# A change to a kernel

A Trainium2 kernel in raw Bass. Each change is traced through the code before it is run; then its result is given, and at the end why.

## The inputs

From the reference program:

~~~python
D_MODEL = 1024
BATCH = 1
SEQ = 1024
DEPTH = 1
DEC_BATCH = 8
DEC_SEQ = 1
PAST_LEN = 2048
PAGE_SIZE = 128
HEAD_DIM = 64
GLA_HEADS = 4
GLA_LOWRANK = 16
GLA_TAU = 16.0
GLA_CHUNK = 64
NSA_HEADS = 8
NSA_KV_HEADS = 2
NSA_GROUP = NSA_HEADS // NSA_KV_HEADS
CMP_BLOCK = 32
CMP_STRIDE = 16
CMP_HIDDEN = 64
SEL_BLOCK = 64
SEL_RATIO = SEL_BLOCK // CMP_STRIDE
SEL_TOPK = 16
WINDOW = 512
NSA_QBLOCK = 128
FORCE_SCORE = 1.0e4
MLSTM_HEADS = 4
MLSTM_CHUNK = 64
CONV_WIDTH = 4
D_FF = 4 * D_MODEL
EPS = 1e-6
GLA_W = GLA_HEADS * HEAD_DIM
NSA_W = NSA_HEADS * HEAD_DIM
KV_W = NSA_KV_HEADS * HEAD_DIM
MLSTM_W = MLSTM_HEADS * HEAD_DIM
MIX_W = GLA_W + NSA_W + MLSTM_W
IN_SPLITS = (GLA_W, GLA_W, GLA_W, GLA_W, GLA_LOWRANK,
             NSA_W, KV_W, KV_W, KV_W, KV_W, KV_W, KV_W, 3 * NSA_HEADS,
             MLSTM_W, MLSTM_W, MLSTM_HEADS, MLSTM_HEADS, MLSTM_W)
IN_W = sum(IN_SPLITS)
kernel_name = 'hybrid_gla_nsa_mlstm_step'
~~~

The reference program's inputs, by name, type and shape:

~~~text
x_prompt: float32 [1, 1024, 1024]
x_sample: float32 [8, 1, 1024]
cache_nsa_kv: float32 [1, 160, 128, 4, 2, 64]
cache_nsa_win: float32 [1, 8, 512, 2, 2, 64]
state_gla: float32 [1, 8, 4, 64, 64]
state_mlstm_c: float32 [1, 8, 4, 64, 64]
state_mlstm_n: float32 [1, 8, 4, 64]
state_mlstm_m: float32 [1, 8, 4]
state_mlstm_conv: float32 [1, 8, 3, 256]
page_table: int32 [8, 16]
norm1_g: float32 [1, 1024]
w_in: float32 [1, 1024, 3120]
gla_a_w: float32 [1, 16, 256]
gla_a_b: float32 [1, 256]
gla_norm_g: float32 [1, 64]
nsa_qk_g: float32 [1, 4, 64]
nsa_gate_b: float32 [1, 24]
cmp_pe: float32 [1, 2, 32, 64]
cmp_w1: float32 [1, 2, 32, 64, 64]
cmp_b1: float32 [1, 2, 64]
cmp_w2: float32 [1, 2, 64, 64]
cmp_b2: float32 [1, 2, 64]
ml_conv_w: float32 [1, 4, 256]
ml_conv_b: float32 [1, 256]
ml_wq: float32 [1, 4, 64, 64]
ml_wk: float32 [1, 4, 64, 64]
ml_gate_b: float32 [1, 2, 4]
ml_norm_g: float32 [1, 64]
ml_skip: float32 [1, 256]
w_out: float32 [1, 1024, 1024]
norm2_g: float32 [1, 1024]
w_up: float32 [1, 1024, 4096]
w_down: float32 [1, 4096, 1024]
~~~

## The kernel

This version passes the check below. Parts that the changes do not touch are left out, as marked.

~~~python
import math
import concourse.bass as bass
from concourse import mybir
from contextlib import ExitStack
F32 = mybir.dt.float32
F32R = mybir.dt.float32r
U32 = mybir.dt.uint32
I32 = mybir.dt.int32
ACT = mybir.ActivationFunctionType
ALU = mybir.AluOpType
AX = mybir.AxisListType
ds = bass.ds
P = 128
D = 1024
T = 1024
NS = 8
TT = T + NS
NT = 3
TC = TT // NT
KD = D // P
TQ = T // P
# ... lines 22 to 28 left out
def semaphores(nc, ctx, stage, also=()):
    held = list(also)
    def give_back():
        nc.clear_and_free_semaphores(held)
        nc.all_engine_barrier()
    ctx.callback(give_back)
    def sem(name):
        held.append(nc.alloc_semaphore(f"{stage}_{name}"))
        return held[-1]
    return sem
# ... lines 39 to 43 left out
        last = nc.tensor.matmul(out, wL, mH, start=False, stop=stop and k == n - 1)
    return last
GQ, GK, GV, GR, GA = 0, 256, 512, 768, 1024
NQ, NG, MU, MV, MI, MF, MO = 1040, 2320, 2344, 2600, 2856, 2860, 2864
# ... lines 48 to 50 left out
NB = T // 16 - 1
# ... lines 52 to 54 left out
COLUMNS = (None, MU, MU + P, GQ, GQ + P, NQ + 4 * P, NQ + 5 * P, NQ + 7 * P, NQ + 9 * P, NQ + 6 * P, NQ + 8 * P,
# ... lines 56 to 58 left out
def project_and_prepare(nc, io, keep):
    x_p = io["x_prompt"].rearrange("b t d -> (b t) d")
    x_s = io["x_sample"].rearrange("b t d -> (b t) d")
    w_in = io["w_in"].rearrange("l d n -> (l d) n").rearrange("(k p) n -> p k n", p=P)
    xTd = io["xT"].rearrange("(k p) t -> p k t", p=P)
    zT, zS = io["zT"], io["zS"]
# ... lines 65 to 71 left out
    whole = lambda s: seq(s, 2) + 1
    ring = lambda s: 0 if s == 0 else (s - 2) % 4
    cols = [slice(third * TC, (third + 1) * TC) for third in range(NT)]
    with ExitStack() as ctx:
        sb = lambda n, s, d=F32: ctx.enter_context(nc.sbuf_tensor(n, s, d))
        sem = semaphores(nc, ctx, "project")
# ... lines 78 to 81 left out
        zb = sb("zb", [P, 4, TT])
# ... lines 83 to 92 left out
        A, B, C, V, E = (hold[:, at:at + n] for at, n in ((HOLD_A, 6912), (HOLD_B, 2080), (HOLD_C, 2048), (HOLD_D, 4096), (HOLD_E, 4128)))
# ... lines 94 to 107 left out
        w1 = V[:, :].rearrange("p (s a r b e) -> p s a r b e", s=2, a=2, r=8, b=2)
        qk_at = [V[:, n * T:(n + 1) * T] for n in (0, 2, 0, 1)] + [qt[:, n, 0:T] for n in range(2)]
        Z = [ctx.enter_context(nc.psum_tensor(f"pz{i}", [P, 512], F32)) for i in range(3)]
        L = [ctx.enter_context(nc.psum_tensor(f"pl{i}", [P, 512], F32)) for i in range(3)]
# ... lines 112 to 118 left out
        z_done, z_copied, z_stored, gates_stored = sem("z_done"), sem("z_copied"), [sem(f"z_stored{i}") for i in range(4)], sem("gates_stored")
# ... lines 120 to 131 left out
        q_stored = [sem(f"q_stored{n}") for n in range(6)]
        w1_stored, qk_high, qk_low = sem("w1_stored"), sem("qk_high"), sem("qk_low")
        qk_low_at = lambda n: V[:, (2 * n + 1) * T:(2 * n + 2) * T] if n < 2 else zb[:, ring(n + 9), 0:T]
        RAW0 = 16 * len(GATES)
        SMALL = 16 * 14
        with nc.Block() as block:
# ... lines 138 to 166 left out
            def _(sp):
                def load_weights(s):
                    sp.wait_ge(wL_ready, s)
                    sp.dma_start(raw[:, :, :], w_in[:, :, COLUMNS[s]:COLUMNS[s] + P]).then_inc(raw_in, 16)
                def store_x(t):
                    n = P if t < TQ else NS
                    sp.wait_ge(xt_copied, 2 * t + 2)
# ... lines 174 to 185 stand in the diff
                sp.wait_ge(set_ready, 1)
                for at, n, to in GATES:
                    sp.dma_start(raw[:, :, to:to + n], w_in[:, :, at:at + n]).then_inc(raw_in, 16)
                for t in range(3, TQ + 1):
                    n, src = (P, x_p[t * P:(t + 1) * P, :]) if t < TQ else (NS, x_s[:, :])
                    sp.wait_ge(xt_done, t - 2)
                    sp.wait_ge(ss_ready, t - 2)
                    sp.dma_start(xin[0:n, t % 3, :], src).then_inc(x_in[t % 3], 16)
# ... lines 194 to 269 left out
                for s in range(19, 25):
# ... lines 271 to 276 left out
                    if s == 22:
                        sp.wait_ge(n_copied, 35)
                        sp.dma_start(zS[:, GV:GV + 256], zsb[:, 0:256]).then_inc(zs_stored, 16)
# ... lines 280 to 288 stand in the diff
                pe.wait_ge(const_ready, 3)
# ... lines 290 to 305 left out
                def product(s, third):
# ... lines 307 to 313 left out
                    split_product(nc, Z[n % 3][:, 0:TC], [(winH[:, s % 2, k, :], winL[:, s % 2, k, :]) for k in range(KD)],
                                  [(hH[:, k, cols[third]], hL[:, k, cols[third]]) for k in range(KD)]).then_inc(z_done, 1)
# ... lines 316 to 517 left out
            def _(act):
# ... lines 519 to 543 left out
                def high_weights(s):
                    act.wait_ge(raw_in, RAW0 + 16 * s)
                    if s >= 2:
                        act.wait_ge(z_done, whole(s - 2))
# ... lines 548 to 554 stand in the diff
                    for third in range(NT):
                        act.wait_ge(la_done, hp * NT + third + 1)
                        nc.scalar.activation(t1[:, cols[third]], L[third][:, 0:TC], ACT.Abs, bias=ab[:, hp:hp + 1]).then_inc(ls_abs, 1)
# ... lines 558 to 564 left out
                def first_out(b, dst, col):
                    nc.scalar.activation(dst[:, 0:4, col:col + P], taken(b)[:, :].rearrange("p (i d) -> p i d", i=4), ACT.Copy).then_inc(n_copied, 1)
                def rest_out(b, dst, col, decoded):
# ... lines 568 to 574 left out
                def mlstm_out(idx):
                    for third in range(NT):
                        act.wait_ge(mqk_done, idx * NT + third + 1)
                        nc.scalar.activation(mqk[:, idx, cols[third]], L[third][:, 0:TC], ACT.Copy,
                                             scale=1.0 if idx < 2 else HD ** -0.5).then_inc(mqk_copied, 1)
# ... lines 580 to 584 left out
                def square(n, s):
# ... lines 586 to 588 left out
                    nc.scalar.activation(qt[:, n % 2, :], zb[:, ring(s), :], ACT.Square).then_inc(sq_ready, 1)
                def high_qk(n):
                    act.wait_ge(qn_ready, n + 1)
# ... lines 592 to 598 stand in the diff
                        act.wait_ge(ssq_done, 3 * n + third + 1)
                        nc.scalar.activation(qt[:, n % 2, cols[third]], L[third][:, 0:TC], ACT.Sqrt,
# ... lines 601 to 616 left out
                act.dma_start(zT[MI:MI + 4, :], zb[64:68, 0, :]).then_inc(gates_stored, 16)
                act.dma_start(zT[MF:MF + 4, :], zb[96:100, 0, :]).then_inc(gates_stored, 16)
                high_weights(3)
                act.wait_ge(small_in, SMALL)
                nc.scalar.activation(ngs, zb[32:56, 0, :], ACT.Sigmoid, bias=ngb[:, :]).then_inc(gates_ready, 1)
# ... lines 622 to 670 left out
                kv = L[2][0:64, 0:2 * NB].rearrange("p (h n) -> p h n", h=2)
# ... lines 672 to 717 left out
                high_weights(17)
# ... lines 719 to 725 stand in the diff
                    high_weights(s)
                    if n == 0:
# ... lines 728 to 734 stand in the diff
                    high_weights(s)
# ... lines 736 to 740 left out
            def _(dve):
# ... lines 742 to 749 left out
                def gained(t):
# ... lines 751 to 754 left out
                    nc.vector.tensor_tensor(hc[:, t % 2, :, 0:n], xTr[t % 7][:, :, 0:n],
                                            g1[:, :].unsqueeze(2).broadcast_to([P, KD, n]), ALU.mult).then_inc(hc_ready, 1)
# ... lines 757 to 766 left out
                def scale_z(s, third):
# ... lines 768 to 771 left out
                    dst = um[:, s - 1, 3 + third * TC:3 + (third + 1) * TC] if s in (1, 2) else zb[:, ring(s), cols[third]]
# ... lines 773 to 960 left out
                normal(1, 10, 2)
# ... lines 962 to 973 stand in the diff
                    scale_z(s, 1)
                    normal(s - 11, s - 2, 1)
                    scale_z(s, 2)
                    low_weights(s + 2)
# ... lines 978 to 984 stand in the diff
                        dve.wait_ge(z_stored[ring(s)], 32)
# ... lines 986 to 992 left out
FULL, WIN, CMP = 1, 2, 0
FIRST_TILE = lambda i, branch: 0 if branch == FULL else max(0, i - 4)
TILES = lambda i, branch: i + 1 if branch == FULL else min(i + 1, 5)
HEAD_TILES = TQ + 5
TILE_ORDER = [(i, kv) for i in range(TQ) for kv in range(2)]
# ... lines 998 to 1004 stand in the diff
        self.units, self.tile_units, self.tile_at = [], [0], []
        self.steps, self.step_at, self.bank, self.freed = [], [0], [], []
        self.groups, self.tile_end = [], []
        self.step_of, self.pm_at = {}, {}
        last_user = [-1] * 4
        ring = 0
        for t, (i, kv) in enumerate(TILE_ORDER):
            for heads in ((0, 1), (2, 3)):
                u = len(self.units)
                self.units.append((i, kv, heads))
                self.tile_at.append(t)
                steps = [(u, CMP, (0, 1, 2, 3))] if heads[0] == 0 else []
# ... lines 1017 to 1019 left out
                for step in steps:
# ... lines 1021 to 1030 left out
                    ring = (ring + wide) % 4
# ... lines 1032 to 1039 left out
        at = 0
# ... lines 1041 to 1046 left out
        wanted, after = [0] * len(self.steps), float(len(self.groups))
# ... lines 1048 to 1052 left out
        for s, (u, branch, heads) in enumerate(self.steps):
# ... lines 1054 to 1074 left out
    def scores_of_block(self, i):
        last = max(t for t, tile in enumerate(TILE_ORDER) if tile[0] == i)
        return self.step_at[self.tile_units[last + 1]]
# ... lines 1078 to 1082 left out
NPAGE = 16
DEC_LOADS = 6 + 4 * NS + NPAGE
def load_decode(sp, io, at, loaded):
    q2, ksn, kwn, v_new, gates, gbias, pages = (at[k] for k in ("q2", "ksn", "kwn", "v_new", "gates", "gbias", "pages"))
    for p in range(NPAGE):
        sp.dma_start(pages[p * 8:p * 8 + 8, :], io["page_table"][:, p:p + 1].rearrange("s a -> a s").broadcast_to([8, NS])).then_inc(loaded, 16)
    for h in range(2):
        rows = slice(h * 64, h * 64 + 64)
        sp.dma_start(q2[rows, :, :], io["qkT"][h * 256:h * 256 + 256, :].rearrange("(g d) s -> d g s", d=64)).then_inc(loaded, 16)
# ... lines 1092 to 1100 left out
def attend_prompt(nc, io, keep, at_dec):
    ident, nat, gnat, kcmp, vcmp, oT = (keep[k] for k in ("ident", "rows_nat", "gates_nat", "kcmpT", "vcmp", "nsaT"))
    sched = Schedule()
# ... lines 1104 to 1120 stand in the diff
        cden, crs = sb("cden", [P, 4, 4]), sb("crs", [P, 2, 4])
        S = ctx.enter_context(nc.psum_tensor("pS", [P, 4 * 512], F32))
        PT = [ctx.enter_context(nc.psum_tensor(f"pT{i}", [P, 512], F32)) for i in range(2)]
# ... lines 1124 to 1130 stand in the diff
            sem("s_done"), sem("nm_ready"), sem("p_ready"), sem("scaled"), sem("rs_ready"), sem("win_scaled"), sem("pt_done"), sem("copied_a"), sem("copied_v"),
            sem("pv_done"), sem("o_used"))
        upper, lower = slice(0, 64), slice(64, P)
        halves = (upper, lower)
        def weights_of(u, h, branch):
            at = sched.pm_at[u, h, branch]
            w = 1 if branch == CMP else TILES(sched.units[u][0], branch)
            part, at = (pm[0], at) if at < PM_SPLIT else (pm[1], at - PM_SPLIT)
            return part[:, at * P:(at + w) * P]
        with nc.Block() as block:
            @block.gpsimd
            def _(pool):
                nc.gpsimd.memset(masks_at[:, :, :], 0.0).then_inc(masks, 1)
                nc.gpsimd.iota(off[:, :], pattern=[[0, 1]], base=0, channel_multiplier=1).then_inc(off_ready, 1)
# ... lines 1145 to 1153 left out
                def scale_sliding(s):
                    u, branch, heads = sched.steps[s]
                    i, kv, own = sched.units[u]
                    pool.wait_ge(rs_ready, sched.win_at[s])
                    for h in heads:
                        gate = (kv * 4 + h) * 3 + WIN
# ... lines 1160 to 1166 stand in the diff
            def _(sp):
                def load_q(n):
# ... lines 1169 to 1189 stand in the diff
            @block.tensor
            def _(pe):
                pe.wait_ge(masks_r, 1)
                pe.wait_ge(c_split, 1)
                def score(s):
                    u, branch, heads = sched.steps[s]
                    i, kv, _ = sched.units[u]
                    bank = S[:, sched.bank[s] * 512:]
# ... lines 1198 to 1207 stand in the diff
                        nc.tensor.matmul(bank[:, 0:4 * P], ident_r[:, :], cmask_r[:, i, :].unsqueeze(1).broadcast_to([P, 4, P]),
                                         start=True, stop=False)
                        for h in range(4):
                            q = qb[:, kv * 4 + h, :]
                            nc.tensor.matmul(bank[:, h * P:(h + 1) * P], q, cHL[:, kv, :], start=False, stop=False)
                            last = nc.tensor.matmul(bank[:, h * P:(h + 1) * P], q, cLH[:, kv, :], start=False, stop=h == 3)
                        last.then_inc(s_done, 1)
                        return
                    nk, k0 = TILES(i, branch), FIRST_TILE(i, branch)
                    keys = kv if branch == FULL else kv + 2
                    if i == 0:
                        nc.tensor.matmul(bank[:, 0:len(heads) * P], ident_r[:, :], diag_r[:, :].unsqueeze(1).broadcast_to([P, len(heads), P]),
# ... lines 1220 to 1227 stand in the diff
                        q = qb[:, kv * 4 + h, :]
                        mine = bank[:, at_head * nk * P:]
                        for b in range(0, nk, 4):
# ... lines 1231 to 1239 stand in the diff
                    last.then_inc(s_done, 1)
                def turn(n):
# ... lines 1242 to 1249 left out
                    for k, (h, branch, c) in enumerate(tiles):
                        last = nc.tensor.transpose(bank[:, k * P:(k + 1) * P], weights_of(u, h, branch)[:, c * P:(c + 1) * P], ident[:, :])
                    last.then_inc(pt_done, 1)
                def weigh(n):
                    u, kind, tiles = sched.groups[n]
                    i, kv, heads = sched.units[u]
                    t = sched.tile_at[u]
                    pe.wait_ge(copied_a if n % 2 == 0 else copied_v, n // 2 + 1)
                    bank, src = O[t % 2], ptT[n % 4]
# ... lines 1259 to 1264 left out
                    else:
                        end = n == sched.tile_end[t]
                        cols = slice(heads[0] // 2 * P, (heads[0] // 2 + 1) * P)
# ... lines 1268 to 1288 left out
            def _(act):
# ... lines 1290 to 1297 left out
                def exponentials(s):
                    u, branch, heads = sched.steps[s]
                    i, kv, own = sched.units[u]
# ... lines 1301 to 1316 left out
                def copy_out(t):
                    i, kv = TILE_ORDER[t]
                    act.wait_ge(pv_done, sched.tile_end[t] + 1)
# ... lines 1320 to 1327 stand in the diff
                    if n - 4 == sched.tile_end[out]:
# ... lines 1329 to 1333 left out
            def _(dve):
                for at in (0, 64):
                    last = nc.vector.tensor_copy(craw[at:at + 64, :, :], kcmp[:, :, :])
                last.then_inc(c_in, 1)
                dve.wait_ge(c_high, 1)
                nc.vector.tensor_tensor(cHL[lower, :, :], craw[lower, :, :], cHL[lower, :, :].bitcast(F32), ALU.subtract)
                nc.vector.tensor_tensor(cLH[upper, :, :], craw[upper, :, :], cLH[upper, :, :].bitcast(F32), ALU.subtract).then_inc(c_split, 1)
                def row_max(s):
                    u, branch, heads = sched.steps[s]
                    i, kv, _ = sched.units[u]
                    dve.wait_ge(s_done, s + 1)
# ... lines 1345 to 1353 left out
                def scale_head(s):
                    u, branch, heads = sched.steps[s]
                    i, kv, own = sched.units[u]
# ... lines 1357 to 1369 left out
                    mine = slice(heads[0] - own[0], heads[-1] - own[0] + 1)
                    nc.vector.reciprocal(rs[:, u % 8, mine, :], den[:, u % 8, mine, :]).then_inc(rs_ready, 1)
                    nc.vector.drain()
                    for h in heads:
                        gate = (kv * 4 + h) * 3 + FULL
# ... lines 1375 to 1377 left out
                def copy_turned(n):
                    dve.wait_ge(pt_done, n + 1)
                    if n >= 4:
# ... lines 1381 to 1401 stand in the diff
NBD = NG16 - 1
# ... lines 1403 to 1405 left out
def gla_and_gather(nc, io, keep, at):
    ident, vnat, decay, onat = (keep[k] for k in ("ident", "v_nat", "decay", "onat"))
    q2, gbias, qbd, q64, gates, rows_of, of_rows, idx, hid, G = (
        at[k] for k in ("q2", "gbias", "qbd", "q64", "gates", "rows_of", "of_rows", "idx", "hid", "G"))
    sS = io["sS"].rearrange("r (a f u p) -> r a f u p", a=2, f=2, u=4)
    zT = io["zT"]
# ... lines 1412 to 1431 stand in the diff
        TP, HIDP, og, kt = ps[0:2], ps[2:4], ps[4], ps[5]
# ... lines 1433 to 1440 left out
        first_level = lambda c: 6 if c < NCH - 1 else 4
# ... lines 1442 to 1450 stand in the diff
        sc_kept, sc_stored = sem("sc_kept"), [sem(f"sc_stored{i}") for i in range(2)]
# ... lines 1452 to 1455 left out
        with nc.Block() as block:
            @block.sync
            def _(sp):
                def load_z(c):
                    sp.dma_start(zq[:, c % 2, :, :], zT[GQ:GQ + 4 * P, c * P:(c + 1) * P].rearrange("(j p) t -> p j t", p=P)
                                 ).then_inc(z_in[c % 2], 16)
                def load_w1(half):
                    at = slice(half * 8, half * 8 + 8)
                    for j in range(2):
                        sp.dma_start(w1[:, j, at, :, :],
                                     io["w1S"].rearrange("p (j r w e) -> p j r w e", j=2, r=16, w=2)[:, j, at, :, :]).then_inc(w_in[half], 16)
# ... lines 1467 to 1469 left out
                sp.wait_ge(gathered[0], 16)
                load_w1(1)
                for s in range(NS):
# ... lines 1473 to 1475 left out
                    for half in range(2):
                        sp.wait_ge(gathered[half], 16 * (s + 1))
                        sp.dma_start(io["vS"][s, :, half * 8:half * 8 + 8, :].rearrange("p r (h d) -> p r h d", h=2),
                                     kv[half][:, :, 3, :, :]).then_inc(v_stored[half], 16)
# ... lines 1480 to 1491 left out
            def _(pool):
                def gather(s, half):
# ... lines 1494 to 1500 stand in the diff
                    pool.wait_ge(factors, c + 1)
                    pool.wait_ge(z_in[c % 2], 16 * (c // 2 + 1))
                    if c >= 2:
# ... lines 1504 to 1512 stand in the diff
                nc.gpsimd.memset(pT[:, :, :, :], 0.0)
                nc.gpsimd.memset(lvl[:, :, :].bitcast(I32), 1).then_inc(zeroed, 1)
                keys(0)
                pool.wait_ge(zeroed, 1)
# ... lines 1517 to 1520 left out
                nc.gpsimd.affine_select(out=lvl[:, 7, :].bitcast(I32), in_=lvl[:, 7, :].bitcast(I32), compare_op=ALU.is_equal, fill=0,
# ... lines 1522 to 1700 left out
            def _(dve):
                def differences(c, levels):
                    b = decay[:, :, c * P:(c + 1) * P]
                    for l in levels:
                        if l < NL:
                            half = 1 << l
                            nb = P // (2 * half)
                            blocks = b.rearrange("p k (b w) -> p k b w", w=2 * half)
# ... lines 1709 to 1751 left out
                def add_hidden(s):
                    dve.wait_ge(hid_copied, s + 1)
                    for h in range(2):
                        own = hid[h * 64:h * 64 + 64, :, s, 0:NBD]
                        last = nc.vector.tensor_tensor(own, HID[h][64:P, :, 1:P], own, ALU.add)
# ... lines 1757 to 1769 stand in the diff
                            copy_fill(it, n)
# ... lines 1771 to 1804 left out
def load_small_steps(sp, io, at, loads):
    zT = io["zT"]
# ... lines 1807 to 1817 left out
def load_steps(sp, io, at, mo_in, loads):
    zT, zS = io["zT"], io["zS"]
# ... lines 1820 to 1857 left out
        last = nc.gpsimd.tensor_copy(b2k[rws, :], b2[:, 0:1])
# ... lines 1859 to 1866 left out
def mlstm_prompt(nc, io, keep, at):
    ident, vnat, mqk, mknat, R, RN, hs = (keep[k] for k in ("ident", "v_nat", "mqk", "mk_nat", "rows", "rows_cols", "hs"))
    with ExitStack() as ctx:
        sb = lambda n, s, d=F32: ctx.enter_context(nc.sbuf_tensor(n, s, d))
        sem = semaphores(nc, ctx, "mlstm")
# ... lines 1872 to 1878 left out
        C = at["C"]
# ... lines 1880 to 1889 left out
        with nc.Block() as block:
            @block.sync
            def _(sp):
                load_steps(sp, io, at, mo_in, step_in)
                for h in range(4):
                    rws, cols = slice((h % 2) * 64, (h % 2) * 64 + 64), slice((h % 2) * 64, (h % 2) * 64 + 64)
# ... lines 1896 to 2027 left out
        at[n] for n in ("win", "qp", "own8", "pick64", "oN", "q64", "kwn", "v_new", "gates", "rows_of", "of_rows"))
    with ExitStack() as ctx:
        sb = lambda n, s, d=F32: ctx.enter_context(nc.sbuf_tensor(n, s, d))
        sem = semaphores(nc, ctx, "step")
        kv = sb("kvd", [P, HP, NS, 65])
        lf, wc, wl, em = (sb(n, [P, HP, NS]) for n in ("lf", "wcd", "wld", "emd"))
        mt, C, stored = at["mt"], at["C"], at["sample_out"]
        qbd, qbm = sb("qbd", [P, HP, NS, 2]), sb("qbm", [P, HP, NS, 2])
# ... lines 2036 to 2038 left out
        S = sb("Sw", [NR, WIN_ROWS])
# ... lines 2040 to 2050 left out
        zeroed, kt_done, copied_v, copied_a, sc_done, new_done, mx_ready, p_ready, pt_done, pt_copied, av_done, reduced, nat_done = (
            sem(n) for n in ("d_zeroed", "kt_done", "copied_v", "copied_a", "wsc_done", "new_done", "mx_ready", "wp_ready", "wpt_done",
                             "wpt_copied", "av_done", "reduced", "nat_done"))
# ... lines 2054 to 2057 left out
        heads = lambda bank, n: bank[0:64, n * 32:n * 32 + 32].rearrange("p (a k s) -> p a k s", a=2, k=2)
# ... lines 2059 to 2292 left out
def decode_tail(nc, io, keep, at):
# ... lines 2294 to 2296 left out
        at[k] for k in ("q64", "gates", "rows_of", "of_rows", "ksn", "v_new", "hid"))
    with ExitStack() as ctx:
        sb = lambda n, s, d=F32: ctx.enter_context(nc.sbuf_tensor(n, s, d))
        prompt_out, sample_out, first_in, gains_in = (at[n] for n in ("prompt_out", "sample_out", "first_in", "gains_in"))
        sem = semaphores(nc, ctx, "blocks", (prompt_out, sample_out, first_in, gains_in))
# ... lines 2302 to 2305 left out
        scratch = at["win"][:, :, :, :].rearrange("p s c x -> p (s c x)")
# ... lines 2307 to 2312 left out
        S = scratch[0:NR, 6 * NS * P:6 * NS * P + L]
# ... lines 2314 to 2327 left out
        MA, MB, VC0, VC1, CB, SR0, SR1, SM = (ctx.enter_context(nc.psum_tensor(f"pb{i}", [P, 512], F32)) for i in range(8))
# ... lines 2329 to 2583 left out
def mix_and_mixer(nc, io, keep, hH, hL):
    ident, eps, ones, uact, onat, nsaT, hs, mixS, pool_flat = (
        keep[k] for k in ("ident", "eps", "ones", "uact", "onat", "nsaT", "hs", "mixS", "onat_flat"))
# ... lines 2587 to 2591 left out
    cols = [slice(third * TC, (third + 1) * TC) for third in range(NT)]
    with ExitStack() as ctx:
        sb = lambda n, s, d=F32: ctx.enter_context(nc.sbuf_tensor(n, s, d))
        sem = semaphores(nc, ctx, "mixer")
# ... lines 2596 to 2612 left out
        with nc.sbuf_tensor("gates_mix", [P, 2, HP, TT], F32) as gates_mix:
# ... lines 2614 to 2633 left out
        stored = [sem(f"y_stored{i}") for i in range(4)]
        LAST = NFG - 1
        OUT = [(third, at, min(P, TC - at)) for third in range(NT) for at in range(0, TC, P)]
        with nc.Block() as block:
# ... lines 2638 to 2890 left out
            def _(dve):
# ... lines 2892 to 3030 left out
                def put_out(i):
                    n = OUT[i][2]
                    dve.wait_ge(out_t, i + 1)
                    if i >= 4:
                        dve.wait_ge(stored[i % 4], 16 * (i // 4))
# ... lines 3036 to 3049 left out
def program(nc, io):
    scratch = lambda n, s: nc.dram_tensor(f"{n}_scratch", s, F32, kind="Internal").ap()
    io["zT"] = scratch("zT", [IN_W, TT])
# ... lines 3053 to 3059 stand in the diff
    io["w1S"] = scratch("w1S", [P, 4096])
    io["sS"] = scratch("sS", [NR, L])
    with ExitStack() as ctx:
        sb = lambda n, s, d=F32: ctx.enter_context(nc.sbuf_tensor(n, s, d))
        keep = {"ident": sb("ident", [P, P]), "eps": sb("eps", [P, 1]), "ones": sb("ones", [P, P])}
# ... lines 3065 to 3070 left out
        with ExitStack() as inner:
            sbi = lambda n, s, d=F32: inner.enter_context(nc.sbuf_tensor(n, s, d, side="right"))
            hold = sbi("hold", [P, HOLD])
            keep.update({
# ... lines 3075 to 3078 left out
                "mqk": hold[:, HOLD_E:HOLD].rearrange("p (j t) -> p j t", j=4), "hold": hold,
                "gates_nat": sbi("gates_nat", [P, 9, 24]),
# ... lines 3081 to 3086 stand in the diff
            keep["onat"] = keep["onat_flat"][:, 0:TQ * 512].rearrange("p (i d) -> p i d", i=TQ)
            keep["nsaT"] = keep["onat_flat"][:, TQ * 512:TQ * D].rearrange("p (k t) -> p k t", k=4)
# ... lines 3089 to 3095 stand in the diff
                "qbd": sbi("qbd_n", [P, NS, 32]), "q64": sbi("q64", [64, NR]), "rows_of": sbi("rows_of", [NR, 16]),
                "of_rows": sbi("of_rows", [16, NR]),
                "hid": keep["onat"][:, :, 256:512].rearrange("p s (j n) -> p j s n", j=2),
                "G": sbi("Gst", [P, HP, P]), **place_small_steps(sbi),
                "prompt_out": nc.alloc_semaphore("prompt_states_out"), "sample_out": nc.alloc_semaphore("sample_states_out"),
                "first_in": nc.alloc_semaphore("first_weights_in"), "gains_in": nc.alloc_semaphore("gains_in"),
            })
            gla_and_gather(nc, io, keep, at)
            at.update(place_steps(sbi, keep))
            at["own4"] = sbi("own4", [P, 4, 8])
# ... lines 3106 to 3117 left out
    arrays, io = {}, {}
# ... lines 3119 to 3121 left out
        io[name] = nc.dram_tensor(f"in_{name}_dram", a.shape, _mybir.dt.from_np(a.dtype), kind="ExternalInput").ap()
# ... lines 3123 to 3129 left out
~~~

## The check

Each version is built for the chip and then run in the instruction-level simulator with its race detector on. The run must end, and the outputs must be finite and agree with the reference within bounds. A version can fail by a data race, a semaphore race, a deadlock, NaN or inf, wrong values, a read of memory that it has not written, or a refusal by the build. The simulator fills memory that was never written with NaN and refuses most reads of bytes that still belong to an earlier tile.

## Change 1, to the kernel above

~~~diff
--- before.py
+++ after.py
@@ -174,12 +174,15 @@
                     sp.dma_start(xTd[:, :, t * P:t * P + n], xTr[t % 7][:, :, 0:n]).then_inc(xt_stored[min(t, 2)], 16)
                 def store_qk(n, s):
                     rows = slice(QK_ROWS[n] * P, QK_ROWS[n] * P + P)
+                    dst = io["kB"] if n < 2 else io["qB"]
+                    first = 2 * (n if n < 2 else n - 2)
                     sp.wait_ge(qn_ready, n + 1)
                     sp.dma_start(io["qkT"][rows, :], zb[:, ring(s), T:TT]).then_inc(q_stored[n], 16)
-                    sp.wait_ge(qk_high, n + 1)
-                    sp.dma_start(io["qkH"][rows, :], qk_at[n]).then_inc(q_stored[n], 16)
-                    sp.wait_ge(qk_low, n + 1)
-                    sp.dma_start(io["qkL"][rows, :], qk_low_at(n)).then_inc(q_stored[n], 16)
+                    for half, ready, src in ((0, qk_high, qk_at[n]), (1, qk_low, qk_low_at(n))):
+                        sp.wait_ge(ready, n + 1)
+                        for h in range(2):
+                            sp.dma_start(dst[:, half, :, first + h, :].rearrange("i d t -> d i t"),
+                                         src[h * 64:h * 64 + 64, :].rearrange("d (i t) -> d i t", t=P)).then_inc(q_stored[n], 16)
                 sp.dma_start(g1[:, :], io["norm1_g"].rearrange("l (k p) -> p (l k)", p=P)).then_inc(g_in, 16)
                 for t in range(3):
                     sp.dma_start(xin[:, t, :], x_p[t * P:(t + 1) * P, :]).then_inc(x_in[t], 16)
@@ -280,9 +283,9 @@
                         sp.dma_start(zS[:, MV:MV + 256], zsb[:, 256:512]).then_inc(zs_stored, 16)
                 sp.wait_ge(out_done, 16 * (3 + 1 + 2 + 4 + NS))
                 for n in range(6):
-                    sp.wait_ge(q_stored[n], 48)
+                    sp.wait_ge(q_stored[n], 80)
                 sp.wait_ge(zs_stored, 16 * 4)
-                for i, stores in enumerate((1, 3, 3, 1)):
+                for i, stores in ((1, 2), (2, 2), (3, 1)):
                     sp.wait_ge(z_stored[i], 16 * stores)
             @block.tensor
             def _(pe):
@@ -548,7 +551,8 @@
                     nc.scalar.activation(winH[:, s % 2, :, :], raw[:, :, :], ACT.Copy).then_inc(wH_ready, 1)
                 def store_z(s):
                     act.wait_ge(z_copied, whole(s))
-                    act.dma_start(zT[COLUMNS[s]:COLUMNS[s] + P, :], zb[:, ring(s), :]).then_inc(z_stored[ring(s)], 16)
+                    stored = z_stored[ring(s)] if s < 22 else keep["late_z"]
+                    act.dma_start(zT[COLUMNS[s]:COLUMNS[s] + P, :], zb[:, ring(s), :]).then_inc(stored, 16)
                 def log_decay(hp):
                     if hp:
                         act.wait_ge(scanned, hp)
@@ -592,7 +596,7 @@
                     if n == 0:
                         act.wait_ge(w1_stored, 16)
                     elif n in (2, 3):
-                        act.wait_ge(q_stored[0], 48)
+                        act.wait_ge(q_stored[0], 80)
                     nc.scalar.activation(qk_at[n].bitcast(F32R), zb[:, ring(n + 9), 0:T], ACT.Copy).then_inc(qk_high, 1)
                 def roots(n):
                     for third in range(NT):
@@ -719,7 +723,7 @@
                 high_qk(4)
                 act.wait_ge(zs_stored, 32)
                 for n in (1, 2, 3):
-                    act.wait_ge(q_stored[n], 48)
+                    act.wait_ge(q_stored[n], 80)
                 for n, s in enumerate((18, 19, 20, 21)):
                     first_out(23 + 3 * n, vnat, n * P)
                     rest_out(23 + 3 * n, vnat, n * P, zsb[:, n * P:(n + 1) * P])
@@ -728,7 +732,7 @@
                         high_qk(5)
                 store_z(19)
                 for n in (4, 5):
-                    act.wait_ge(q_stored[n], 48)
+                    act.wait_ge(q_stored[n], 80)
                 for n, s in enumerate((22, 23)):
                     first_out(35 + 2 * n, mknat, n * P)
                     rest_out(35 + 2 * n, mknat, n * P, None)
@@ -962,12 +966,12 @@
                 for s in range(13, 17):
                     if s == 13:
                         dve.wait_ge(n_copied, 20)
-                        dve.wait_ge(q_stored[0], 48)
+                        dve.wait_ge(q_stored[0], 80)
                     elif s == 14:
                         dve.wait_ge(n_copied, 23)
-                        dve.wait_ge(q_stored[1], 48)
+                        dve.wait_ge(q_stored[1], 80)
                     else:
-                        dve.wait_ge(q_stored[s - 13], 48)
+                        dve.wait_ge(q_stored[s - 13], 80)
                     scale_z(s, 0)
                     low_qk(s - 12)
                     normal(s - 11, s - 2, 0)
@@ -978,7 +982,7 @@
                     normal(s - 11, s - 2, 2)
                 for s in range(17, NSLOT):
                     if s < 19:
-                        dve.wait_ge(q_stored[s - 13], 48)
+                        dve.wait_ge(q_stored[s - 13], 80)
                     elif s < 23:
                         dve.wait_ge(n_copied, 26 + 3 * (s - 19))
                     else:
@@ -998,7 +1002,7 @@
 BLOCK_ORDER = list(dict.fromkeys(i for i, kv in TILE_ORDER))
 KEY_PARTS = (0, 1, 2, 4, 6, 8)
 NQS = 4
-PM_TILES, PM_SPLIT = 64, 32
+PM_TILES, PM_SPLIT = 56, 32
 LEAD, RATE, SCALE_LAG = 3, 1.5, 1
 class Schedule:
     def __init__(self):
@@ -1104,17 +1108,22 @@
     NU, NG_ALL = len(sched.units), len(sched.groups)
     with ExitStack() as ctx:
         sb = lambda n, s, d=F32: ctx.enter_context(nc.sbuf_tensor(n, s, d))
-        sem = semaphores(nc, ctx, "attend")
-        kHL, kLH = sb("kHL", [P, 4, T], F32R), sb("kLH", [P, 4, T], F32R)
+        sem = semaphores(nc, ctx, "attend", (keep["late_z"],))
+        kHL, kLH = sb("kHL", [P, TQ, 4, P], F32R), sb("kLH", [P, TQ, 4, P], F32R)
+        at_dec["pages_at"] = nc.sbuf_base
+        with ExitStack() as ahead:
+            pages_ahead = at_dec["pages_ahead"] = ahead.enter_context(nc.sbuf_tensor("pages_ahead", [P, 8 * 512], F32))
+        sb("ahead_rest", [P, 8 * P])
+        qS = [sb(f"qS{n}", [P, 8, P], F32R) for n in range(NQS)]
         free = keep["onat"][:, :, :].rearrange("p i d -> p (i d)")
-        cHL, cLH, craw = sb("cHL", [P, 2, P], F32R), sb("cLH", [P, 2, P], F32R), sb("craw", [P, 2, P])
+        pm = (free[:, 0:PM_SPLIT * P], sb("pm", [P, (PM_TILES - PM_SPLIT) * P]))
+        cHL, cLH = sb("cHL", [P, 2, P], F32R), sb("cLH", [P, 2, P], F32R)
         diag_r, edge_r, ident_r, cmask_r = (sb("diag_r", [P, P], F32R), sb("edge_r", [P, P], F32R), sb("ident_r", [P, P], F32R),
                                             sb("cmask_r", [P, TQ, P], F32R))
-        pm = (free[:, 0:PM_SPLIT * P], sb("pm", [P, (PM_TILES - PM_SPLIT) * P]))
         free2 = keep["hs"][:, :, :, :].rearrange("p i h e -> p (i h e)")
         ptT = [free2[:, n * 4 * P:(n + 1) * 4 * P] for n in range(4)]
-        qS = [sb(f"qS{n}", [P, 8, P], F32R) for n in range(NQS)]
-        masks_at = pm[1][:, 0:10 * P].rearrange("p (i c) -> p i c", c=P)
+        craw = sb("craw", [P, 2, P])
+        masks_at = pm[0][:, (PM_SPLIT - 10) * P:PM_SPLIT * P].rearrange("p (i c) -> p i c", c=P)
         diag, edge, cmask = masks_at[:, 0, :], masks_at[:, 1, :], masks_at[:, 2:10, :]
         nm, mx = sb("nm", [P, 4, 4]), sb("mx", [P, 4])
         den, rs = sb("den", [P, 8, 2, 2]), sb("rs", [P, 8, 2, 2])
@@ -1124,7 +1133,8 @@
         O = [ctx.enter_context(nc.psum_tensor(f"pO{i}", [P, 512], F32)) for i in range(2)]
         q_in = [sem(f"q_in{n}") for n in range(NQS)]
         k_in = [sem(f"k_in{n}") for n in range(len(KEY_PARTS) - 1)]
-        dec_in, off_ready = sem("dec_in"), sem("off_ready")
+        dec_in, off_ready, idx_ready = sem("dec_in"), sem("off_ready"), sem("idx_ready")
+        cache = io["cache_nsa_kv"].rearrange("l n (g r) k h d -> (l n g) (r k h d)", r=8)
         pages, off, idx = (at_dec[k] for k in ("pages", "off", "idx"))
         c_in, c_high, c_split, masks, masks_r = sem("c_in"), sem("c_high"), sem("c_split"), sem("masks"), sem("masks_r")
         s_done, nm_ready, p_ready, scaled, rs_ready, win_scaled, pt_done, copied_a, copied_v, pv_done, o_used = (
@@ -1160,7 +1170,16 @@
                         last = nc.gpsimd.tensor_scalar(weights_of(u, h, WIN), weights_of(u, h, WIN), rs[:, u % 8, h - own[0], 1:2],
                                                        gnat[:, i, gate:gate + 1], ALU.mult, ALU.mult)
                     last.then_inc(win_scaled, 1)
+                def gather_ahead():
+                    pool.wait_ge(idx_ready, 1)
+                    pool.wait_ge(s_done, sched.scores_of_block(BLOCK_ORDER[-2]))
+                    nc.gpsimd.indirect_dma_start(out=pages_ahead[:, :], out_offset=None, in_=cache,
+                                                 in_offset=bass.IndirectOffsetOnAxis(ap=idx[:, 0, 0:1].bitcast(U32), axis=0)
+                                                 ).then_inc(at_dec["gathered0"], 16)
+                ahead_at = [s for s in range(len(sched.steps)) if sched.steps[s][1] == WIN and sched.units[sched.steps[s][0]][0] == BLOCK_ORDER[-1]][3]
                 for s in range(len(sched.steps)):
+                    if s == ahead_at:
+                        gather_ahead()
                     if sched.steps[s][1] == WIN:
                         scale_sliding(s)
             @block.sync
@@ -1169,21 +1188,20 @@
                     i = BLOCK_ORDER[n]
                     if n >= NQS:
                         sp.wait_ge(s_done, sched.scores_of_block(BLOCK_ORDER[n - NQS]))
-                    for half, part in zip(halves, ("qkH", "qkL")):
-                        sp.dma_start(qS[n % NQS][half, :, :].bitcast(F32),
-                                     io[part][0:4 * P, i * P:(i + 1) * P].rearrange("(h d) t -> d h t", d=64)).then_inc(q_in[n % NQS], 16)
+                    sp.dma_start(qS[n % NQS][:, :, :].bitcast(F32), io["qB"][i].rearrange("p d h t -> (p d) h t")).then_inc(q_in[n % NQS], 16)
                 def load_keys(n):
-                    cols = slice(KEY_PARTS[n] * P, KEY_PARTS[n + 1] * P)
-                    for tile, parts in ((kHL, ("qkH", "qkL")), (kLH, ("qkL", "qkH"))):
-                        for half, part in zip(halves, parts):
-                            sp.dma_start(tile[half, :, cols].bitcast(F32),
-                                         io[part][4 * P:6 * P, cols].rearrange("(n d) t -> d n t", d=64)).then_inc(k_in[n], 16)
-                for n in range(NQS):
+                    blocks = slice(KEY_PARTS[n], KEY_PARTS[n + 1])
+                    sp.dma_start(kHL[:, blocks, :, :].bitcast(F32), io["kB"][blocks].rearrange("i p d n t -> (p d) i n t")).then_inc(k_in[n], 16)
+                    for half in range(2):
+                        sp.dma_start(kLH[halves[half], blocks, :, :].bitcast(F32),
+                                     io["kB"][blocks, 1 - half].rearrange("i d n t -> d i n t")).then_inc(k_in[n], 16)
+                for n in range(NQS - 1):
                     load_q(n)
                     load_keys(n)
-                for n in range(NQS, len(KEY_PARTS) - 1):
+                for n in range(NQS - 1, len(KEY_PARTS) - 1):
                     load_keys(n)
-                for n in range(NQS, TQ):
+                sp.wait_ge(keep["late_z"], 16 * 3)
+                for n in range(NQS - 1, TQ):
                     load_q(n)
                 load_decode(sp, io, at_dec, dec_in)
                 sp.wait_ge(dec_in, 16 * DEC_LOADS)
@@ -1198,10 +1216,10 @@
                     n_q = BLOCK_ORDER.index(i)
                     qb = qS[n_q % NQS]
                     if s == sched.step_at[u] and sched.first_of_tile(u):
-                        pe.wait_ge(q_in[n_q % NQS], 32 * (n_q // NQS + 1))
+                        pe.wait_ge(q_in[n_q % NQS], 16 * (n_q // NQS + 1))
                         for n in range(len(KEY_PARTS) - 1):
                             if KEY_PARTS[n] <= i:
-                                pe.wait_ge(k_in[n], 64)
+                                pe.wait_ge(k_in[n], 48)
                     if sched.freed[s]:
                         pe.wait_ge(p_ready, sched.freed[s])
                     if branch == CMP:
@@ -1220,8 +1238,8 @@
                                          start=True, stop=False)
                         for n, h in enumerate(heads):
                             q, out = qb[:, kv * 4 + h, :], bank[:, n * P:(n + 1) * P]
-                            nc.tensor.matmul(out, q, kHL[:, keys, 0:P], start=False, stop=False)
-                            last = nc.tensor.matmul(out, q, kLH[:, keys, 0:P], start=False, stop=h == heads[-1])
+                            nc.tensor.matmul(out, q, kHL[:, 0, keys, :], start=False, stop=False)
+                            last = nc.tensor.matmul(out, q, kLH[:, 0, keys, :], start=False, stop=h == heads[-1])
                         last.then_inc(s_done, 1)
                         return
                     for at_head, h in enumerate(heads):
@@ -1231,9 +1249,9 @@
                             m = min(4, nk - b)
                             cut = [(c, mask) for c, mask in ((nk - 1, diag_r), (0 if branch == WIN and i >= 4 else -1, edge_r))
                                    if b <= c < b + m]
-                            out, at = mine[:, b * P:(b + m) * P], slice((k0 + b) * P, (k0 + b + m) * P)
-                            nc.tensor.matmul(out, q, kHL[:, keys, at], start=True, stop=False)
-                            last = nc.tensor.matmul(out, q, kLH[:, keys, at], start=False, stop=not cut)
+                            out, at = mine[:, b * P:(b + m) * P], slice(k0 + b, k0 + b + m)
+                            nc.tensor.matmul(out, q, kHL[:, at, keys, :], start=True, stop=False)
+                            last = nc.tensor.matmul(out, q, kLH[:, at, keys, :], start=False, stop=not cut)
                             for n, (c, mask) in enumerate(cut):
                                 last = nc.tensor.matmul(mine[:, c * P:(c + 1) * P], ident_r[:, :], mask[:, :],
                                                         start=False, stop=n == len(cut) - 1)
@@ -1320,8 +1338,11 @@
                     nc.scalar.activation(oT[:, kv * 2:kv * 2 + 2, i * P:(i + 1) * P],
                                          O[t % 2][:, 0:2 * P].rearrange("p (j t) -> p j t", j=2), ACT.Copy).then_inc(o_used, 1)
                 out = 0
+                first_own = min(s for s in range(len(sched.steps)) if sched.pm_at[sched.steps[s][0], sched.steps[s][2][-1], sched.steps[s][1]] >= PM_SPLIT)
                 for n in range(NG_ALL):
                     for s in sched.placed[n]:
+                        if s == first_own:
+                            act.wait_ge(keep["late_z"], 16 * 3)
                         exponentials(s)
                     if n % 2 == 0:
                         copy_turned(n)
@@ -1381,21 +1402,24 @@
                         dve.wait_ge(pv_done, n - 3)
                     w = len(sched.groups[n][2]) * P
                     nc.vector.tensor_copy(ptT[n % 4][:, 0:w], PT[n % 2][:, 0:w]).then_inc(copied_v, 1)
+                def gather_rows():
+                    dve.wait_ge(off_ready, 1)
+                    dve.wait_ge(dec_in, 16 * DEC_LOADS)
+                    nc.vector.tensor_scalar(off[:, :], off[:, :], 7, 1, ALU.bitwise_and, ALU.logical_shift_left)
+                    nc.vector.tensor_scalar(pages[:, :], pages[:, :], 4, None, ALU.logical_shift_left)
+                    nc.vector.drain()
+                    nc.vector.tensor_tensor(idx[:, 0, :], pages[:, :], off[:, :].broadcast_to([P, NS]), ALU.bitwise_or)
+                    nc.vector.drain()
+                    nc.vector.tensor_scalar(idx[:, 1, :], idx[:, 0, :], 1, None, ALU.bitwise_or).then_inc(idx_ready, 1)
                 for n in range(NG_ALL):
+                    if n == sched.tile_end[-3] + 1:
+                        gather_rows()
                     for s in sched.placed[n]:
                         row_max(s)
                     for s in sched.scaling[n]:
                         scale_head(s)
                     if n % 2:
                         copy_turned(n)
-                dve.wait_ge(off_ready, 1)
-                dve.wait_ge(dec_in, 16 * DEC_LOADS)
-                nc.vector.tensor_scalar(off[:, :], off[:, :], 7, 1, ALU.bitwise_and, ALU.logical_shift_left)
-                nc.vector.tensor_scalar(pages[:, :], pages[:, :], 4, None, ALU.logical_shift_left)
-                nc.vector.drain()
-                nc.vector.tensor_tensor(idx[:, 0, :], pages[:, :], off[:, :].broadcast_to([P, NS]), ALU.bitwise_or)
-                nc.vector.drain()
-                nc.vector.tensor_scalar(idx[:, 1, :], idx[:, 0, :], 1, None, ALU.bitwise_or)
 NR = 8 * NS
 L = 2048
 NG16 = L // 16
@@ -1412,20 +1436,24 @@
     cache = io["cache_nsa_kv"].rearrange("l n (g r) k h d -> (l n g) (r k h d)", r=8)
     with ExitStack() as ctx:
         sb = lambda n, s, d=F32: ctx.enter_context(nc.sbuf_tensor(n, s, d))
-        sem = semaphores(nc, ctx, "gla")
+        sem = semaphores(nc, ctx, "gla", (at["gathered0"],))
         spare = keep["rows_nat"][:, :, :].rearrange("p i c -> p (i c)")
         dd = [spare[:, n * HP * 9 * P:(n + 1) * HP * 9 * P].rearrange("p (k l t) -> p k l t", k=HP, l=9) for n in range(2)]
         kd = [spare[:, 2 * HP * 9 * P:2 * HP * 9 * P + HP * 8 * P].rearrange("p (k l t) -> p k l t", k=HP, l=8), sb("kd1", [P, HP, 8, P])]
         zq = sb("zq", [P, 2, 4, P])
+        lvl = sb("lvl", [P, 8, P], U32)
+        w1 = sb("w1_heads", [P, 2, 16, 2, 64])
+        if at["pages_at"] > nc.sbuf_base:
+            sb("pages_pad", [P, (at["pages_at"] - nc.sbuf_base) // 4])
+        sb("pages_kept", [P, 8 * 512])
+        second = sb("page_rows1", [P, 8 * 512])
         eb = sb("eb", [P, 2, HP])
-        lvl = sb("lvl", [P, 8, P], U32)
         pT = sb("pTg", [P, 2, HP, P])
         kn = sb("kn", [P, HP, P])
         carry, warm = sb("carry", [1, 1]), sb("warm_exp", [1, 1])
         sst = sb("sst", [P, 2, 2 * P])
-        rows = sb("page_rows", [P, 2, 8 * 512])
-        kv = [rows[:, half, :].rearrange("p (r k h d) -> p r k h d", r=8, k=4, h=2) for half in range(2)]
-        w1 = sb("w1_heads", [P, 2, 16, 2, 64])
+        rows = [at["pages_ahead"], second]
+        kv = [rows[half][:, :].rearrange("p (r k h d) -> p r k h d", r=8, k=4, h=2) for half in range(2)]
         tr = keep["hs"][:, :, :, :].rearrange("p i h e -> p (i h e)")[:, 0:4 * 512].rearrange("p (a b) -> p a b", a=4)
         sc = ctx.enter_context(nc.psum_tensor("prs", [P, 1024], F32))
         ps = [ctx.enter_context(nc.psum_tensor(f"pr{i}", [P, 512], F32)) for i in range(6)]
@@ -1442,9 +1470,10 @@
         def copies(s, n):
             own = by_act if n in by_act else by_dve
             return len(own) * s + own.index(n) + 1
+        q_zeroed = sem("q_zeroed")
         zeroed, gated, q_laid, setup, masked, small_in = sem("zeroed"), sem("gated"), sem("q_laid"), sem("setup"), sem("masked"), sem("small_in")
         z_in, w_in, gathered, v_stored = (
-            [sem(f"z_in{i}") for i in range(2)], [sem(f"w_in{i}") for i in range(2)], [sem(f"gathered{i}") for i in range(2)],
+            [sem(f"z_in{i}") for i in range(2)], [sem(f"w_in{i}") for i in range(2)], [at["gathered0"], sem("gathered1")],
             [sem(f"v_stored{i}") for i in range(2)])
         f_done, copied_a, copied_v, f_used, hid_copied, hid_ready = (
             sem("f_done"), sem("copied_a"), sem("copied_v"), sem("f_used"), sem("hid_copied"), sem("hid_ready"))
@@ -1494,7 +1523,7 @@
                     if s:
                         pool.wait_ge(f_done, NFILL * (s - 1) + 6 * half + 6)
                         pool.wait_ge(v_stored[half], 16 * s)
-                    nc.gpsimd.indirect_dma_start(out=rows[:, half, :], out_offset=None, in_=cache,
+                    nc.gpsimd.indirect_dma_start(out=rows[half][:, :], out_offset=None, in_=cache,
                                                  in_offset=bass.IndirectOffsetOnAxis(ap=idx[:, half, s:s + 1].bitcast(U32), axis=0)
                                                  ).then_inc(gathered[half], 16)
                 def keys(c):
@@ -1504,9 +1533,8 @@
                         pool.wait_ge(og_done, c - 1)
                     nc.gpsimd.tensor_tensor(kd[c % 2][:, :, :, :], zq[:, c % 2, 2:4, :].unsqueeze(2).broadcast_to([P, HP, 8, P]),
                                             dd[c % 2][:, :, 0:8, :], ALU.mult).then_inc(keyed, 1)
-                gather(0, 0)
+                nc.gpsimd.memset(qbd[:, :, :], 0.0).then_inc(q_zeroed, 1)
                 gather(0, 1)
-                nc.gpsimd.memset(qbd[:, :, :], 0.0)
                 nc.gpsimd.memset(rows_of[:, :], 1.0)
                 nc.gpsimd.memset(of_rows[:, :], 1.0)
                 nc.gpsimd.memset(G[:, :, :], 0.0)
@@ -1757,13 +1785,14 @@
                     last.then_inc(hid_ready, 1)
                 nc.vector.tensor_tensor(gates[:, :], gates[:, :], gbias[:, :], ALU.add).then_inc(gated, 1)
                 differences(0, range(9)).then_inc(diffs, 1)
-                dve.wait_ge(zeroed, 1)
+                dve.wait_ge(q_zeroed, 1)
                 for h in range(2):
                     rws = slice(h * 64, h * 64 + 64)
                     last = nc.vector.tensor_copy(qbd[rws, :, h * 4:h * 4 + 4], q2[rws, :, :].rearrange("p g s -> p s g"))
                     nc.vector.tensor_copy(q64[:, :].rearrange("p (s h g) -> p s h g", h=2, g=4)[:, :, h, :],
                                           q2[rws, :, :].rearrange("p g s -> p s g"))
                 last.then_inc(q_laid, 1)
+                dve.wait_ge(zeroed, 1)
                 for it in range(NCH):
                     for n in range(NFILL):
                         if n in by_dve:
@@ -3053,7 +3082,7 @@
     io["zS"] = scratch("zS", [NS, IN_W])
     io["xT"] = scratch("xT", [D, TT])
     io["qkT"] = scratch("qkT", [6 * P, NS])
-    io["qkH"], io["qkL"] = scratch("qkH", [6 * P, T]), scratch("qkL", [6 * P, T])
+    io["qB"], io["kB"] = scratch("qB", [TQ, 2, 64, 8, P]), scratch("kB", [TQ, 2, 64, 4, P])
     io["vS"] = scratch("vS", [NS, P, 16, P])
     io["moS"] = scratch("moS", [P, HP * TT])
     io["grS"] = scratch("grS", [P, HP * TT])
@@ -3081,6 +3110,7 @@
                 "kcmpT": sbi("kcmpT", [64, 2, P]), "vcmp": sbi("vcmp", [P, 2, 64]),
                 "rows": sbi("rows", [P, T]),
             })
+            keep["late_z"] = nc.alloc_semaphore("late_z_stored")
             project_and_prepare(nc, io, keep)
             keep["hs"] = sb("hs", [P, NCH, 4, 65])
             keep["onat_flat"] = sb("onat", [P, KD * TT])
@@ -3089,7 +3119,7 @@
             at = {
                 "q2": sbi("q2", [P, 4, NS]), "ksn": sbi("ksn", [64, NS, 2]), "kwn": sbi("kwn", [64, NS, 2]),
                 "v_new": sbi("v_new", [16, 2, 64]), "gates": sbi("gates_dec", [NR, 3]), "gbias": sbi("gbias2", [NR, 3]),
-                "pages": sbi("pages", [P, NS], I32), "off": sbi("off", [P, 1], I32), "idx": sbi("idx", [P, 2, NS], I32),
+                "gathered0": nc.alloc_semaphore("first_pages"), "pages": sbi("pages", [P, NS], I32), "off": sbi("off", [P, 1], I32), "idx": sbi("idx", [P, 2, NS], I32),
             }
             attend_prompt(nc, io, keep, at)
             at.update({
~~~

### Trace

1. The hunks in order.
- `store_qk`: one small store plus four block stores per n, into `qB`/`kB`; `q_stored[n]` now ends at 80.
- Stage end of `sp`: waits 80, and z_stored counts (1,2),(2,2),(3,1).
- `store_z`: s >= 22 increments `keep["late_z"]`.
- `high_qk`, the act loops and the dve loops: 48 becomes 80.
- `PM_TILES` 64 to 56.
- `attend_prompt` allocations: `kHL`/`kLH` become [P,8,4,128]; `pages_ahead` is entered and left; `ahead_rest` is new; `qS`, `pm`, `craw` and `masks_at` move.
- New `idx_ready` and `cache`.
- pool `gather_ahead`; sp loads; pe waits 16 and 48 and key indices; act `first_own` wait; dve `gather_rows` moved into the loop.
- `gla_and_gather`: reordered buffers, `rows` as a list, `gathered0` from `at`, `q_zeroed`, no `gather(0, 0)`.
- `program`: DRAM scratches `qB`, `kB`, and semaphores `late_z`, `gathered0`.

2. Do the counts and shapes of `store_qk` agree? Per n there is 1 + 2 halves x 2 heads = 5 DMAs, so 80. All printed waits read 80. `dst[:, half, :, first + h, :]` is [8,64,128], turned to d i t = [64,8,128]; the source is [64,1024] split to [64,8,128]. For n=0,1 `first` is 0,2 inside 4; for n=2..5 it is 0,2,4,6 inside 8. The source partition is dim 0 alone. `COLUMNS[9]` is NQ+6P and `COLUMNS[10]` is NQ+8P, so n=0 is the FULL keys and n=1 the WIN keys. That gives kB rows 0,1 and 2,3, which is what `keys = kv if branch == FULL else kv + 2` reads. The `QK_ROWS` values and the later columns are left out.

3. Does the reading side match? `qB[i]` as "(p d) h t" puts half 0 (high) on partitions 0-63 and half 1 (low) on 64-127, the old order of `zip(halves, ("qkH", "qkL"))`. Strides of p and d merge (64*8*P against 8*P). `kHL` likewise takes high above low. `kLH[halves[half]]` takes `1 - half`, so low is above. Both keep the old layout. k_in gets 1 + 2 DMAs = 48 and q_in one = 16 per turn; pe waits 48 and 16*(n_q//4+1). The matmul operand `kHL[:, at, keys, :]` is [128,m,128] with m <= 4, 512 columns at most, equal to `out`. A three-dimensional moving operand already stands beside a flat output in the mask matmul.

4. Are the z_stored counts right? Ring is (s-2)%4: slots 22, 23, 24 use rings 0, 1, 2. The old counts (1,3,3,1) minus one each for rings 0, 1, 2 give (0,2,2,1), as written. The dve wait `z_stored[ring(s)], 32`, in the branch after `s < 23`, is for s=23 (ring 1) and s=24 (ring 2). Each ring still receives two earlier stores, so 32 is reached and the wait is for exactly those. No deadlock there.

5. The late stores still read `zb` when the project stage ends. Which attend buffers lie over rings 0 to 2? With NCH of 8 the left side after the project stage is `hs` 8*260*4 = 8320 bytes and onat 33024, then kHL and kLH 32768, `ahead_rest` 4096, qS0-2 12288, qS3 4096, pm[1] 24*512 = 12288. From the start of `hs`, qS3 begins at 90496 and pm[1] ends at 106880. Guards: sp issues `sp.wait_ge(keep["late_z"], 16 * 3)` before `load_q(3)`, the first write of qS3; act waits the same 48 before step `first_own`, the first with a tile at or above `PM_SPLIT`. Mask memsets moved to pm[0], which is outside this window. So the guarded window is 16384 bytes, and rings 0-2 need 3*1032*4 = 12384. Where `zb` begins depends on lines 78 to 81, which are left out. No printed line shows an unguarded overlap; this stays a residual risk.

6. Does `first_own` catch the first pm[1] write? It takes the least s whose last head's tile is at 32 or more. On the first pass around the ring the last head has the largest place, so no earlier step reaches 32. Later pool and dve scaling touches only tiles that act has written. `masks_at` now covers tiles 22 to 31 of pm[0]. Its contents are consumed before `masks_r`; pe waits masks_r before any score, and exponentials follow s_done, so the overwrite is ordered.

7. Does `gather_ahead` overwrite live bytes? `pages_ahead` is 4096 floats = 16384 bytes at `pages_at`, covering ahead_rest (4096) and qS0 to qS2 (12288), ending exactly where qS3 starts. pool waits s_done for all steps of `BLOCK_ORDER[-2]`, n=6, in qS2; n=4 and n=5 used qS0 and qS1 earlier, and n=7 is in qS3. No later load_q writes qS0-2. `pool.wait_ge(s_done, ...)` orders the reads, since pe's increments sit on the matmuls, which the Trainium skill (TensorE page) says complete in program order.

8. Who writes idx first? dve `gather_rows` at group tile_end[-3]+1 waits off_ready (pool's early iota) and dec_in. It writes idx[:,0], drains, then writes idx[:,1] with idx_ready, so idx[:,0] has landed. Can pool and dve wait on each other? pool stops before the fourth WIN step of block 7; dve arrives once the groups through tile 13 (block 6) are through, and those need only win_scaled of earlier steps. dec_in needs sp past `load_q(7)`, which needs scores of BLOCK_ORDER[3]. Those are long done, so there is no cycle. Four units in block 7 give at least four WIN steps, so index [3] exists.

9. Does `pages_ahead` keep its address and bytes in gla? Before pages_kept: kd1 8192, zq 4096, lvl 4096, w1 2*16*2*64*4 = 16384, sum 32768. In attend, kHL + kLH = 32768 from the same base. So `pages_at` equals `nc.sbuf_base`, no pad is made, and `pages_kept` reserves the same 16384 bytes. Nothing in gla writes `pages_kept`, so its bytes stay the gather's. Readers wait gathered[0] >= 16, including `sp.wait_ge(gathered[half], 16 * (s + 1))`.

10. Semaphores across stages: late_z is in attend's held list, fully waited at 48, then cleared. gathered0 is not in attend's list but in gla's, so attend's clear leaves its count. The second half-0 gather waits f_done, which follows the first.

11. `q_zeroed`: the memset of qbd carries it; dve waits it before writing qbd. The `zeroed` wait now follows q_laid and still stands before the loop, so later users keep their order.

12. Space: attend gains 4096 (ahead_rest) and loses 8 tiles x 512 = 4096; gla replaces one 32768-byte tensor with two of 16384. No growth. A 56-tile ring holds one unit's 2*13 + 4 = 30; the allocation code, in lines 1054 to 1074, is left out.

13. Weighing: every printed count, shape and address closes. The riskiest new access is the store of zb left in flight past its stage, closed by `act.wait_ge(keep["late_z"], 16 * 3)` and its sp twin, with zb's start unseen. Next is the gather over qS0-2, closed by the s_done wait. The forecast is a pass; were it to fail, a data race around zb would be the likeliest form.

Verdict before the run: it passes the check (chance of passing: 77 in 100).

### Result

The version passed the check. It also gave the right result on a Trainium2 chip.

## Why change 1 passed

A near version failed with a data race:

~~~text
RaceCondition: Single-core race (core 0)
WRITE(qS0) without proper synchronization with prior op READ(zb) that updates late_z_stored to 32, but this WRITE only waited on late_z_stored >= 0. Both are SDMA packets (numbered per (queue, engine) ring, over the whole run, in the order their producers registered them): prior is packets on HWDGE queue of Activation (qActDynamicHW) engines 0,1,2,3,4,5,6,7,8,9,10,11,12,13,14,15 (#8 on engine 0); current is packets on HWDGE queue of SP (qSPDynamicHW) engines 0,1,2,3,4,5,6,7,8,9,10,11,12,13,14,15 (#141 on engine 0): different DMA queues, and nothing but a waited semaphore orders packets across  [cut]
[cut]
~~~

From that version to this one:

~~~diff
--- before.py
+++ after.py
@@ -1111,4 +1111,9 @@
         sem = semaphores(nc, ctx, "attend", (keep["late_z"],))
         kHL, kLH = sb("kHL", [P, TQ, 4, P], F32R), sb("kLH", [P, TQ, 4, P], F32R)
+        at_dec["pages_at"] = nc.sbuf_base
+        with ExitStack() as ahead:
+            pages_ahead = at_dec["pages_ahead"] = ahead.enter_context(nc.sbuf_tensor("pages_ahead", [P, 8 * 512], F32))
+        sb("ahead_rest", [P, 8 * P])
+        qS = [sb(f"qS{n}", [P, 8, P], F32R) for n in range(NQS)]
         free = keep["onat"][:, :, :].rearrange("p i d -> p (i d)")
         pm = (free[:, 0:PM_SPLIT * P], sb("pm", [P, (PM_TILES - PM_SPLIT) * P]))
@@ -1118,9 +1123,4 @@
         free2 = keep["hs"][:, :, :, :].rearrange("p i h e -> p (i h e)")
         ptT = [free2[:, n * 4 * P:(n + 1) * 4 * P] for n in range(4)]
-        at_dec["pages_at"] = nc.sbuf_base
-        with ExitStack() as ahead:
-            pages_ahead = at_dec["pages_ahead"] = ahead.enter_context(nc.sbuf_tensor("pages_ahead", [P, 8 * 512], F32))
-        sb("ahead_rest", [P, 8 * P])
-        qS = [sb(f"qS{n}", [P, 8, P], F32R) for n in range(NQS)]
         craw = sb("craw", [P, 2, P])
         masks_at = pm[0][:, (PM_SPLIT - 10) * P:PM_SPLIT * P].rearrange("p (i c) -> p i c", c=P)
@@ -1196,10 +1196,11 @@
                         sp.dma_start(kLH[halves[half], blocks, :, :].bitcast(F32),
                                      io["kB"][blocks, 1 - half].rearrange("i d n t -> d i n t")).then_inc(k_in[n], 16)
-                for n in range(NQS):
+                for n in range(NQS - 1):
                     load_q(n)
                     load_keys(n)
-                for n in range(NQS, len(KEY_PARTS) - 1):
+                for n in range(NQS - 1, len(KEY_PARTS) - 1):
                     load_keys(n)
-                for n in range(NQS, TQ):
+                sp.wait_ge(keep["late_z"], 16 * 3)
+                for n in range(NQS - 1, TQ):
                     load_q(n)
                 load_decode(sp, io, at_dec, dec_in)
@@ -1441,15 +1442,15 @@
         kd = [spare[:, 2 * HP * 9 * P:2 * HP * 9 * P + HP * 8 * P].rearrange("p (k l t) -> p k l t", k=HP, l=8), sb("kd1", [P, HP, 8, P])]
         zq = sb("zq", [P, 2, 4, P])
+        lvl = sb("lvl", [P, 8, P], U32)
+        w1 = sb("w1_heads", [P, 2, 16, 2, 64])
+        if at["pages_at"] > nc.sbuf_base:
+            sb("pages_pad", [P, (at["pages_at"] - nc.sbuf_base) // 4])
+        sb("pages_kept", [P, 8 * 512])
+        second = sb("page_rows1", [P, 8 * 512])
         eb = sb("eb", [P, 2, HP])
-        lvl = sb("lvl", [P, 8, P], U32)
         pT = sb("pTg", [P, 2, HP, P])
         kn = sb("kn", [P, HP, P])
         carry, warm = sb("carry", [1, 1]), sb("warm_exp", [1, 1])
         sst = sb("sst", [P, 2, 2 * P])
-        w1 = sb("w1_heads", [P, 2, 16, 2, 64])
-        second = sb("page_rows1", [P, 8 * 512])
-        if at["pages_at"] > nc.sbuf_base:
-            sb("pages_pad", [P, (at["pages_at"] - nc.sbuf_base) // 4])
-        sb("pages_kept", [P, 8 * 512])
         rows = [at["pages_ahead"], second]
         kv = [rows[half][:, :].rearrange("p (r k h d) -> p r k h d", r=8, k=4, h=2) for half in range(2)]
~~~

The easiest place to break is the set of `zT` stores that leave the project stage in flight: `store_z` for slots 22 to 24 increments `late_z`, and its end no longer waits for them. They still read `zb`, so the rule, stated by the message, is that only a waited semaphore orders packets of different DMA queues.

In the near version `qS0` stood after `pm`, `cHL`/`cLH` and the masks: counted from `hs`, at 98176 to 102272. `load_q(0)` ran with no `late_z` wait. The message names exactly that: WRITE(qS0) from SP against READ(zb) on the Activation queue that updates `late_z` to 32, likely the second late store, slot 23.

Here `qS` follows `ahead_rest`. `qS0` to `qS2` occupy 78208 to 90496, `qS3` starts at 90496 and `pm[1]` ends at 106880. The loop now loads only `range(NQS - 1)`, and `sp.wait_ge(keep["late_z"], 16 * 3)` precedes `load_q(3)`; act has the same wait before `first_own`. Where `zb` starts is not printed, so which ring meets which buffer is likely only.

Moving `pages_at` forced the gla reorder: `kd1`, `zq`, `lvl` and `w1` total 32768 bytes, so `pages_kept` lands on `pages_ahead`.

The trace in hindsight. The forecast was right. Step 5 decided it: it named the in-flight stores reading `zb` and both `late_z` waits, and its byte sums recount correctly. Step 5 left open where `zb` begins, since those lines are left out; the passing run settles for the checker that nothing unordered touches the late rows, and the reported chip run gave the right result. Step 6 on the `pm` ring's first pass, step 8 on the number of WIN steps and on what dve needs to reach `gather_rows`, and step 2 on `QK_ROWS` also rested on left-out lines; the pass bears them out only as far as no fault appeared. Step 9's 32768 recounts.

To carry over. When a change lets DMA stores outlive their stage, map the next stage's buffers by address over the source they still read, and check that every first writer there, loads on another queue included, waits for the stores' full count.
